# Reordering of query splits and output-projection matmuls in the stick-breaking loop, and a sample-first order with engine rebalancing in the tail projection

A Trainium2 kernel in raw Bass, reviewed for correctness before it was run.

## The reference

~~~python
import jax, jax.numpy as jnp
from jax import lax
import numpy as np
D_MODEL = 1024
BATCH = 1
SEQ = 2048
DEPTH = 1
DEC_BATCH = 1
DEC_SEQ = 32
PAST_LEN = 512
CHUNK = 64
HEAD_DIM = 64
MIX_WIDTH = D_MODEL
SB_HEADS = (MIX_WIDTH // 2) // HEAD_DIM
WIN_HEADS = (MIX_WIDTH // 2) // HEAD_DIM
WIN_KV_HEADS = 2
WIN_GROUP = WIN_HEADS // WIN_KV_HEADS
WINDOW = 128
Q_BLOCK = 128
SB_WIDTH = SB_HEADS * HEAD_DIM
WIN_WIDTH = WIN_HEADS * HEAD_DIM
WIN_KV_WIDTH = WIN_KV_HEADS * HEAD_DIM
SPLIT_SIZES = (SB_WIDTH, SB_WIDTH, SB_WIDTH, SB_WIDTH,
               WIN_WIDTH, WIN_KV_WIDTH, WIN_KV_WIDTH, WIN_WIDTH)
IN_WIDTH = sum(SPLIT_SIZES)
RMS_EPS = 1e-6
kernel_name = 'hybrid_stickbreak_swa_stream_step'
def rms_norm(x, g):
    xf = x.astype(jnp.float32)
    y = xf * lax.rsqrt(jnp.mean(xf * xf, axis=-1, keepdims=True) + RMS_EPS)
    return (y * g.astype(jnp.float32)).astype(x.dtype)
def alibi_slopes(n):
    return 2.0 ** (-8.0 * jnp.arange(1, n + 1, dtype=jnp.float32) / n)
def project(x, norm_g, w_in, q_norm_g, k_norm_g):
    B, T = x.shape[:2]
    z = rms_norm(x, norm_g) @ w_in
    offs = np.cumsum((0,) + SPLIT_SIZES)
    p = [z[..., int(offs[i]):int(offs[i + 1])] for i in range(len(SPLIT_SIZES))]
    sb_q = p[0].reshape(B, T, SB_HEADS, HEAD_DIM)
    sb_k = p[1].reshape(B, T, SB_HEADS, HEAD_DIM)
    sb_v = p[2].reshape(B, T, SB_HEADS, HEAD_DIM)
    win_q = rms_norm(p[4].reshape(B, T, WIN_HEADS, HEAD_DIM), q_norm_g)
    win_k = rms_norm(p[5].reshape(B, T, WIN_KV_HEADS, HEAD_DIM), k_norm_g)
    win_v = p[6].reshape(B, T, WIN_KV_HEADS, HEAD_DIM)
    return sb_q, sb_k, sb_v, p[3], win_q, win_k, win_v, p[7]
def combine(x, sb_o, sb_gate, win_o, win_gate, w_out):
    B, T = x.shape[:2]
    mixed = jnp.concatenate([sb_o.reshape(B, T, SB_WIDTH) * jax.nn.silu(sb_gate),
                             win_o.reshape(B, T, WIN_WIDTH) * jax.nn.silu(win_gate)], axis=-1)
    return x + mixed @ w_out
def stick_breaking(q, k, v, q_pos, k_pos):
    z = jnp.einsum('bqhd,bkhd->bhqk', q, k).astype(jnp.float32) * (HEAD_DIM ** -0.5)
    mask = k_pos[None, :] < q_pos[:, None]
    log_keep = jnp.where(mask, jax.nn.log_sigmoid(-z), 0.0)
    after = lax.cumsum(log_keep, axis=3, reverse=True) - log_keep
    w = jnp.where(mask, jnp.exp(jax.nn.log_sigmoid(z) + after), 0.0)
    return jnp.einsum('bhqk,bkhd->bqhd', w.astype(v.dtype), v)
def sb_prompt(q, k, v):
    B, S = q.shape[:2]
    nb = S // Q_BLOCK
    qb = q.reshape(B, nb, Q_BLOCK, SB_HEADS, HEAD_DIM).transpose(1, 0, 2, 3, 4)
    pos = jnp.arange(S)
    qpos = pos.reshape(nb, Q_BLOCK)
    out = lax.map(lambda a: stick_breaking(a[0], k, v, a[1], pos), (qb, qpos))
    return out.transpose(1, 0, 2, 3, 4).reshape(B, S, SB_HEADS, HEAD_DIM)
def sink_attention(q, k, v, keep, dist, slopes, sink):
    s = jnp.einsum('bnqhgd,bnkhd->bnhgqk', q, k).astype(jnp.float32) * (HEAD_DIM ** -0.5)
    s = s - slopes.reshape(WIN_KV_HEADS, WIN_GROUP)[:, :, None, None] * dist
    s = jnp.where(keep[None, :, None, None], s, -jnp.inf)
    sk = sink.astype(jnp.float32).reshape(WIN_KV_HEADS, WIN_GROUP)[:, :, None, None]
    m = jnp.maximum(jnp.max(s, axis=-1, keepdims=True), sk)
    p = jnp.exp(s - m)
    p = p / (jnp.sum(p, axis=-1, keepdims=True) + jnp.exp(sk - m))
    return jnp.einsum('bnhgqk,bnkhd->bnqhgd', p.astype(v.dtype), v)
def window_prompt(q, k, v, slopes, sink):
    B, S = q.shape[:2]
    nc = S // CHUNK
    nprev = WINDOW // CHUNK
    tk = WINDOW + CHUNK
    pad = ((0, 0), (WINDOW, 0), (0, 0), (0, 0))
    kp = jnp.pad(k, pad).reshape(B, nc + nprev, CHUNK, WIN_KV_HEADS, HEAD_DIM)
    vp = jnp.pad(v, pad).reshape(B, nc + nprev, CHUNK, WIN_KV_HEADS, HEAD_DIM)
    kb = jnp.concatenate([kp[:, i:i + nc] for i in range(nprev + 1)], axis=2)
    vb = jnp.concatenate([vp[:, i:i + nc] for i in range(nprev + 1)], axis=2)
    qc = q.reshape(B, nc, CHUNK, WIN_KV_HEADS, WIN_GROUP, HEAD_DIM)
    i = jnp.arange(CHUNK)
    j = jnp.arange(tk)
    dist = jnp.abs((j[None, :] - WINDOW) - i[:, None]).astype(jnp.float32)
    kpos = jnp.arange(nc)[:, None] * CHUNK - WINDOW + j[None, :]
    keep = jnp.broadcast_to((kpos >= 0)[:, None, :], (nc, CHUNK, tk))
    o = sink_attention(qc, kb, vb, keep, dist, slopes, sink)
    return o.reshape(B, S, WIN_HEADS, HEAD_DIM)
def window_sample(q, k_all, v_all, slopes, sink):
    B, T = q.shape[:2]
    tk = k_all.shape[1]
    tpos = (tk - T) + jnp.arange(T)
    spos = jnp.arange(tk)
    dist = jnp.abs(tpos[:, None] - spos[None, :]).astype(jnp.float32)
    keep = jnp.ones((1, T, tk), dtype=bool)
    qc = q.reshape(B, 1, T, WIN_KV_HEADS, WIN_GROUP, HEAD_DIM)
    o = sink_attention(qc, k_all[:, None], v_all[:, None], keep, dist, slopes, sink)
    return o.reshape(B, T, WIN_HEADS, HEAD_DIM)
def setup_inputs(seed: int = 0) -> dict:
    key = jax.random.key(seed)
    ks = jax.random.split(key, 13)
    f32 = jnp.float32
    return {
        'x_prompt': jax.random.normal(ks[0], (BATCH, SEQ, D_MODEL), f32),
        'x_sample': jax.random.normal(ks[1], (DEC_BATCH, DEC_SEQ, D_MODEL), f32),
        'cache_sb_k': jax.random.normal(ks[2], (DEPTH, DEC_BATCH, PAST_LEN, SB_HEADS, HEAD_DIM), f32),
        'cache_sb_v': jax.random.normal(ks[3], (DEPTH, DEC_BATCH, PAST_LEN, SB_HEADS, HEAD_DIM), f32),
        'cache_win_k': jax.random.normal(ks[4], (DEPTH, DEC_BATCH, WINDOW, WIN_KV_HEADS, HEAD_DIM), f32),
        'cache_win_v': jax.random.normal(ks[5], (DEPTH, DEC_BATCH, WINDOW, WIN_KV_HEADS, HEAD_DIM), f32),
        'norm_g': 1.0 + 0.02 * jax.random.normal(ks[6], (DEPTH, D_MODEL), f32),
        'w_in': jax.random.normal(ks[7], (DEPTH, D_MODEL, IN_WIDTH), f32) * D_MODEL ** -0.5,
        'q_norm_g': 1.0 + 0.02 * jax.random.normal(ks[8], (DEPTH, HEAD_DIM), f32),
        'k_norm_g': 1.0 + 0.02 * jax.random.normal(ks[9], (DEPTH, HEAD_DIM), f32),
        'attn_sink': 0.5 * jax.random.normal(ks[10], (DEPTH, WIN_HEADS), f32),
        'w_out': jax.random.normal(ks[11], (DEPTH, MIX_WIDTH, D_MODEL), f32) * MIX_WIDTH ** -0.5,
    }
def reference(x_prompt, x_sample, cache_sb_k, cache_sb_v, cache_win_k, cache_win_v,
              norm_g, w_in, q_norm_g, k_norm_g, attn_sink, w_out):
    slopes = alibi_slopes(WIN_HEADS)
    xp, xs = x_prompt, x_sample
    p_sbk, p_sbv, p_wk, p_wv = [], [], [], []
    s_sbk, s_sbv, s_wk, s_wv = [], [], [], []
    for l in range(DEPTH):
        sq, sk, sv, sg, wq, wk, wv, wg = project(xp, norm_g[l], w_in[l], q_norm_g[l], k_norm_g[l])
        sb_o = sb_prompt(sq, sk, sv)
        win_o = window_prompt(wq, wk, wv, slopes, attn_sink[l])
        xp = combine(xp, sb_o, sg, win_o, wg, w_out[l])
        p_sbk.append(sk)
        p_sbv.append(sv)
        p_wk.append(wk[:, -WINDOW:])
        p_wv.append(wv[:, -WINDOW:])
        sq, sk, sv, sg, wq, wk, wv, wg = project(xs, norm_g[l], w_in[l], q_norm_g[l], k_norm_g[l])
        past = cache_sb_k.shape[2]
        t_new = xs.shape[1]
        k_all = jnp.concatenate([cache_sb_k[l], sk], axis=1)
        v_all = jnp.concatenate([cache_sb_v[l], sv], axis=1)
        sb_o = stick_breaking(sq, k_all, v_all, past + jnp.arange(t_new), jnp.arange(past + t_new))
        wk_all = jnp.concatenate([cache_win_k[l], wk], axis=1)
        wv_all = jnp.concatenate([cache_win_v[l], wv], axis=1)
        win_o = window_sample(wq, wk_all, wv_all, slopes, attn_sink[l])
        xs = combine(xs, sb_o, sg, win_o, wg, w_out[l])
        s_sbk.append(sk)
        s_sbv.append(sv)
        s_wk.append(wk_all[:, -WINDOW:])
        s_wv.append(wv_all[:, -WINDOW:])
    return (xp, xs,
            jnp.stack(p_sbk), jnp.stack(p_sbv), jnp.stack(p_wk), jnp.stack(p_wv),
            jnp.stack(s_sbk), jnp.stack(s_sbv), jnp.stack(s_wk), jnp.stack(s_wv))
_drawn_inputs = setup_inputs
def setup_inputs(seed=0):
    import zlib
    import numpy as np
    out = dict(_drawn_inputs(seed))
    spreads = {}
    factors = {'norm_g': 2.708, 'q_norm_g': 8.0, 'attn_sink': 6.772}
    for name, (base, spread) in spreads.items():
        noise = np.random.default_rng([zlib.crc32(name.encode()), seed]).standard_normal(out[name].shape)
        drawn = base * np.exp(spread * noise) if base else spread * noise
        out[name] = __import__('jax').numpy.asarray(drawn.astype(out[name].dtype))
    for name, factor in factors.items():
        out[name] = (out[name] * factor).astype(out[name].dtype)
    return out
~~~

## The kernel before

This version passed the check below.

Parts that the change does not touch are left out, as marked.

~~~python
from contextlib import ExitStack
import concourse.bass as bass
from concourse import mybir
F32 = mybir.dt.float32
F32R = mybir.dt.float32r
ACT = mybir.ActivationFunctionType
ALU = mybir.AluOpType
AX = mybir.AxisListType
P = 128
T, NS, D = 2048, 32, 1024
TT = T + NS
DT = D // P
HD, HEADS, KV = 64, 8, 2
PAIRS = HEADS // 2
GROUP = HEADS // KV
SB = 512
NSB = T // SB
QB = SB // P
PAST, WINDOW = 512, 128
EPS = 1e-6
MASKED = 1e30
SCALE = HD ** -0.5
SLOPE = [2.0 ** (-8.0 * (h + 1) / HEADS) for h in range(HEADS)]
COL_Q, COL_K, COL_V, COL_G, COL_WQ, COL_WK, COL_WV, COL_WG = 0, 512, 1024, 1536, 2048, 2560, 2688, 2816
# ... lines 25 to 28 left out
def norm_stage(nc, s, ctx_x):
    with ExitStack() as ctx:
        sb = lambda name, shape, dt=F32: ctx.enter_context(nc.sbuf_tensor(name, shape, dt))
        sem = lambda name: ctx.enter_context(nc.semaphore(name))
        XB = 3
# ... lines 34 to 45 left out
        ps = [ctx.enter_context(nc.psum_tensor(f"xt{i}", [P, SB], F32)) for i in range(DT)]
# ... lines 47 to 52 left out
        GAINS = 2
        x_sb = s.x_prompt.rearrange("(s j p) d -> s p j d", p=P, j=QB)
        @block.sync
        def _(sp):
            sp.dma_start(grow[:], s.norm_g.rearrange("o (a p) -> (o a) p", p=P)).then_inc(small_in, 16)
            for half in range(2):
                sp.dma_start(qkrow[0:1, half * HD:(half + 1) * HD], s.q_norm_g).then_inc(small_in, 16)
                sp.dma_start(qkrow[1:2, half * HD:(half + 1) * HD], s.k_norm_g).then_inc(small_in, 16)
            sp.dma_start(xs_rows[:], s.x_sample).then_inc(small_in, 16)
            for t in range(NSB):
# ... lines 63 to 180 left out
def weight_parts(nc, ctx, tag, sets):
    w = Shared()
    w.raw = ctx.enter_context(nc.sbuf_tensor(f"{tag}_w_raw", [P, DT, P], F32))
    w.hi = [ctx.enter_context(nc.sbuf_tensor(f"{tag}_w_hi{n}", [P, DT, P], F32R)) for n in range(sets)]
    w.lo = [ctx.enter_context(nc.sbuf_tensor(f"{tag}_w_lo{n}", [P, DT, P], F32R)) for n in range(sets)]
    w.before = 0
    w.raw_in, w.hi_ready, w.lo_ready = (
        ctx.enter_context(nc.semaphore(f"{tag}_w_{n}")) for n in ("raw_in", "hi_ready", "lo_ready"))
# ... lines 189 to 206 left out
GROUPS = [(SB * t, SB) for t in range(NSB)] + [(T, NS)]
NG = len(GROUPS)
BANK = [0, 1, 0, 1, 2]
AHEAD = 2
def wait_bank(pe, group_free, first, t):
    back = {0: 3, 1: 3, 2: 2, 3: 2, 4: NG}[t]
    pe.wait_ge(group_free, first + t - back + 1 + AHEAD)
def window_project_stage(nc, s):
    with ExitStack() as ctx:
        sb = lambda name, shape, dt=F32: ctx.enter_context(nc.sbuf_tensor(name, shape, dt))
        sem = lambda name: ctx.enter_context(nc.semaphore(name))
# ... lines 218 to 225 left out
        bank = [ctx.enter_context(nc.psum_tensor(f"a_ps{i}", [P, SB], F32)) for i in range(5)]
# ... lines 227 to 233 left out
        QC = 4
# ... lines 235 to 272 left out
        def _(act):
# ... lines 274 to 280 left out
            def chunk(c, u, begins=False):
                first = NG * c
                for t, (t0, n) in enumerate(GROUPS):
                    m, g = first + t, (NG * u + t) % 2
                    act.wait_ge(group_ready, m + 1)
                    act.wait_ge(normed, m - 1 + AHEAD)
# ... lines 287 to 333 left out
        def _(pe):
# ... lines 335 to 338 left out
            def chunk(c, u, begins=False):
                first = NG * c
                pe.wait_ge(w.lo_ready, c + 1)
                for t, (t0, n) in enumerate(GROUPS):
                    wait_bank(pe, group_free, first, t)
                    project(pe, s, w, u % 2, bank[BANK[t]][:, 0:n], t0, n).then_inc(group_ready, 1)
                    if t or not begins:
                        sum_squares(first + t - 1, GROUPS[t - 1][1], (NG * u + t - 1) % 2)
            chunk(0, 0, begins=True)
            with pe.Fori(0, QC // 2) as i:
                chunk(2 * i + 1, 1)
                chunk(2 * i + 2, 0)
            first = NG * (QC + 1)
            pe.wait_ge(w.lo_ready, QC + 2)
            def turn_v(t, n):
                pe.wait_ge(v_raw, t + 1)
                pe.wait_ge(rooted, first + AHEAD)
                pe.wait_ge(v_rows, t)
                pe.wait_ge(v_hi, t)
# ... lines 358 to 361 left out
            for t, (t0, n) in enumerate(GROUPS):
                if t < 2:
                    wait_bank(pe, group_free, first, t)
                elif t < NSB:
                    pe.wait_ge(v_raw, t - 1)
# ... lines 367 to 369 left out
                else:
                    sum_squares(first - 1, NS, 0)
            turn_v(NG - 1, NS)
def pair_project_stage(nc, s):
    with ExitStack() as ctx:
        sb = lambda name, shape, dt=F32: ctx.enter_context(nc.sbuf_tensor(name, shape, dt))
        sem = lambda name: ctx.enter_context(nc.semaphore(name))
        K, V, Q, G, WG = range(5)
        SETS = [0, 1, 2, 0, 1]
        COLS = [COL_K, COL_V, COL_Q, COL_G, COL_WG]
        SLOTS, STEPS = 5 * NG, 2 * QB
# ... lines 381 to 400 left out
        bank = [ctx.enter_context(nc.psum_tensor(f"b_ps{i}", [P, SB], F32)) for i in range(3)]
        turned_ps = ctx.enter_context(nc.psum_tensor("b_turned", [P, SB], F32))
        score = ctx.enter_context(nc.psum_tensor("b_score", [P, GROUP, 2 * P], F32))
        pt_ps = ctx.enter_context(nc.psum_tensor("b_pt", [P, GROUP * P], F32))
        o_ps = ctx.enter_context(nc.psum_tensor("b_o", [P, GROUP * P], F32))
# ... lines 406 to 437 left out
        def _(sp):
            sp.dma_start(sink[:], s.attn_sink.to_broadcast([P, HEADS])).then_inc(sinks_in, 16)
            def load_block(b, i, j):
                sp.wait_ge(q_ready, b)
                sp.wait_ge(k_ready, b)
                for half in range(2):
                    r = slice(half * HD, (half + 1) * HD)
                    sp.dma_start(qraw[r], s.normT_q[:, :, bass.ds(P * b, P)]).then_inc(block_in, 16)
                    sp.dma_start(kraw[r], s.normT_k[:, :, bass.ds(P * b, P)]).then_inc(block_in, 16)
# ... lines 447 to 749 left out
class OutProjection:
    def __init__(self, nc, s, ctx, tag="p", weights=None, other=None):
        sb = lambda name, shape, dt=F32: ctx.enter_context(nc.sbuf_tensor(f"{tag}_{name}", shape, dt))
        sem = lambda name: ctx.enter_context(nc.semaphore(f"{tag}_{name}"))
        self.s = s
        self.o, self.gate, self.x = sb("o", [P, DT, P]), sb("gate", [P, DT, P]), sb("x", [P, D])
        self.mixed, self.y = sb("mixed", [P, DT, P]), sb("y", [P, D])
        self.m_hi, self.m_lo = sb("m_hi", [P, DT, P], F32R), sb("m_lo", [P, DT, P], F32R)
        self.gate_loaded, self.o_loaded, self.x_loaded, self.y_stored = (
            sem(name) for name in ("gate_loaded", "o_loaded", "x_loaded", "y_stored"))
# ... lines 760 to 764 left out
        self.sig, self.silu, self.mix_ready, self.hi_ready, self.lo_ready, self.summed, self.y_ready = self.counts
        self.sets = 2 if weights else 1
        bank = lambda n: ctx.enter_context(nc.psum_tensor(f"{tag}_ps{n}", [P, D // 2], F32))
        if weights:
# ... lines 769 to 775 left out
    def used(self, eng, signal, r, each=1):
        if self.sets == 1:
            eng.wait_ge(signal, each * r)
        elif r >= 2:
            eng.wait_ge(signal, each * (r - 1))
    def loads(self, r):
        return (r if self.sets == 1 else r // 2) + 1
    def raw_w(self, e):
        return self.gate[:].rearrange("p a c -> p (a c)") if e == 0 else self.x[:]
    def load_w(self, sp, n, e):
        if not (isinstance(n, int) and n == 0):
            sp.wait_ge(self.w_lo_ready, n - 1)
        sp.dma_start(self.raw_w(e), self.s.w_out[:, n, :]).then_inc(self.w_in[e], 16)
    def split_w_hi(self, act, n, e, half):
        act.wait_ge(self.w_in[e], 16 * half + 16)
        act.activation(self.w_hi[:, n, :], self.raw_w(e), ACT.Copy).then_inc(self.w_hi_ready, 1)
    def split_w_lo(self, pool, n, e):
# ... lines 793 to 808 left out
    def sigmoid(self, act, r, cols=P):
        act.wait_ge(self.gate_loaded, 16 * self.loads(r))
        self.used(act, self.lo_ready, r)
        act.activation(self.mixed[:, :, 0:cols], self.gate[:, :, 0:cols], ACT.Sigmoid).then_inc(self.sig, 1)
    def silu_gate(self, eng, r, cols=P):
        eng.wait_ge(self.sig, r + 1)
        eng.tensor_tensor(self.mixed[:, :, 0:cols], self.mixed[:, :, 0:cols], self.gate[:, :, 0:cols],
                           ALU.mult).then_inc(self.silu, 1)
    def gate_o(self, eng, r, cols=P):
        eng.wait_ge(self.silu, r + 1)
        eng.wait_ge(self.o_loaded, 16 * self.loads(r))
        eng.tensor_tensor(self.mixed[:, :, 0:cols], self.mixed[:, :, 0:cols], self.o[:, :, 0:cols],
                           ALU.mult).then_inc(self.mix_ready, 1)
    def split_hi(self, act, r, cols=P):
        act.wait_ge(self.mix_ready, r + 1)
        self.used(act, self.summed, r, 2)
        act.activation(self.m_hi[:, :, 0:cols], self.mixed[:, :, 0:cols], ACT.Copy).then_inc(self.hi_ready, 1)
    def split_lo(self, dve, r, cols=P):
        dve.wait_ge(self.hi_ready, r + 1)
        dve.tensor_tensor(self.m_lo[:, :, 0:cols], self.mixed[:, :, 0:cols], f32(self.m_hi[:, :, 0:cols]),
                          ALU.subtract).then_inc(self.lo_ready, 1)
    def products(self, pe, r, half, tiles):
        cols = slice(half * D // 2, (half + 1) * D // 2)
        if tiles[0] == 0:
            pe.wait_ge(self.lo_ready, r + 1)
            if self.sets == 1:
                pe.wait_ge(self.y_ready, 2 * r + half)
            else:
                self.used(pe, self.y_ready, r, 2)
        for dt in tiles:
            pe.matmul(self.ps[half][:], self.m_hi[:, dt, :], self.w_hi[:, dt, cols], start=(dt == 0), stop=False)
            pe.matmul(self.ps[half][:], self.m_hi[:, dt, :], self.w_lo[:, dt, cols], start=False, stop=False)
            last = pe.matmul(self.ps[half][:], self.m_lo[:, dt, :], self.w_hi[:, dt, cols], start=False,
                             stop=(dt == DT - 1))
        if tiles[-1] == DT - 1:
            last.then_inc(self.summed, 1)
    def residual(self, dve, r, half, cols=P):
        c = slice(half * D // 2, (half + 1) * D // 2)
        dve.wait_ge(self.summed, 2 * r + half + 1)
        dve.wait_ge(self.x_loaded, 16 * self.loads(r))
        dve.wait_ge(self.y_stored, 16 * (self.loads(r) - 1))
        dve.tensor_tensor(self.y[0:cols, c], self.ps[half][0:cols, :], self.x[0:cols, c], ALU.add).then_inc(self.y_ready, 1)
def stick_breaking_stage(nc, s, proj):
    with ExitStack() as ctx:
        sb = lambda name, shape, dt=F32: ctx.enter_context(nc.sbuf_tensor(name, shape, dt))
        sem = lambda name: ctx.enter_context(nc.semaphore(name))
# ... lines 855 to 866 left out
        score = [ctx.enter_context(nc.psum_tensor(f"c_score{h}", [P, SB], F32)) for h in range(2)]
        turn_ps = [ctx.enter_context(nc.psum_tensor(f"c_turn{h}", [P, SB], F32)) for h in range(QB)]
        o_ps = ctx.enter_context(nc.psum_tensor("c_o", [P, SB], F32))
# ... lines 870 to 904 left out
        TILES = {1: (4, 11, 14), 2: (2, 13, 19), 3: (1, 15, 24)}
        def projection_tiles(q, u, s):
            if q == 0:
                return []
            each = TILES[q][0]
            return [(half, n) for half in range(2) for n in range(DT)
                    if n // each == 4 * u + s - TILES[q][1 + half]]
        def residual_due(q, u, s):
            if q == 0:
                return []
            each, slots = TILES[q][0], 8 * (q + 1)
            return [half for half in range(2)
                    if min(TILES[q][1 + half] + DT // each, slots - 1) == 4 * u + s]
        def iterations(eng, body):
            for q in range(NSB):
# ... lines 920 to 923 left out
        def _(sp):
            def load_q(q, p, e, nth):
                sp.wait_ge(q_lo_ready, nth)
                n = 4 * q + p
                for half in range(2):
                    sp.dma_start(qraw[e][half * HD:(half + 1) * HD, :],
                                 s.qT_all[bass.ds(n, 1), e * HD:(e + 1) * HD, :]
                                 .rearrange("o d t -> (o d) t")).then_inc(q_in[e], 16)
# ... lines 932 to 1003 left out
        def _(pool):
# ... lines 1005 to 1016 left out
            def body(q, p, last):
                for u in range(2 * (q + 1)):
                    following, nxt = step_after(q, p, u + 1, last), step_after(q, p, u + 2, last)
                    due = q_due(q, p, u, last)
                    if following:
                        weigh(following, 1)
                        weigh(following, 2)
                    if following:
                        weigh(following, 3)
                    if due:
                        q_lo_part(due)
                    if nxt:
                        weigh(nxt, 0)
                    if not q:
                        proj.split_w_lo(pool, 2 * p + u, u)
            pool.wait_ge(start_done, 1)
            for u in range(3):
                q_lo_part(Step(0, 0, u))
            for j in range(QB):
                weigh(Step(0, 0, 0), j, initial=True)
            weigh(Step(0, 0, 1), 0, initial=True)
            iterations(pool, body)
        @block.scalar
        def _(act):
            def q_hi_part(st, between, initial=False):
                act.wait_ge(q_in[st.e], 32 * (st.head_e + 1))
                if not initial:
                    act.wait_ge(scored, 4 * (st.number - between))
                act.activation(q_hi[st.e][:], qraw[st.e][:], ACT.Copy).then_inc(q_hi_ready, 1)
            def sigmoids(st, j, initial=False):
                n = width(st, j)
                act.wait_ge(scored, 4 * st.number + j + 1)
                if not initial or j > 1:
                    act.wait_ge(scanned, 4 * st.number + j - 1)
                act.activation(keep[:, j % 2, 0:n], score[j % 2][:, 0:n], ACT.Sigmoid, scale=-SCALE)\
                   .then_inc(keep_ready, 1)
                if not initial:
                    act.wait_ge(weighted, 4 * st.number + j - 3)
                act.activation(take[:, j, 0:n], score[j % 2][:, 0:n], ACT.Sigmoid, scale=SCALE)\
                   .then_inc(take_ready, 1)
            def back_hi(st, u, n):
                act.wait_ge(turned, 4 * st.number + n + 1)
                act.wait_ge(mixed, 4 * st.number + (n - 3 if u else 0))
                c = slice(P * n if st.diagonal else 0, SB)
                act.activation(w_hi[n][:, c], turn_ps[n][:, c], ACT.Copy).then_inc(hi_ready, 1)
            def finish(st):
                act.wait_ge(mixed, 4 * st.number + 4)
                act.wait_ge(o_stored[st.e], 16 * st.head_e)
                act.activation(o_sum[st.e][HD:P, :], o_ps[HD:P, :], ACT.Copy).then_inc(o_lo_out, 1)
            def body(q, p, last):
                for u in range(2 * (q + 1)):
                    st, nxt = Step(q, p, u), step_after(q, p, u + 2, last)
                    due = q_due(q, p, u, last)
                    back_hi(st, u, 0)
                    if nxt:
                        sigmoids(nxt, 0)
                    if q >= 2 and u == 1:
                        proj.sigmoid(act, 4 * (q - 1) + p)
                    if q == 1 and u == 2:
                        proj.split_hi(act, 4 * (q - 1) + p)
                    back_hi(st, u, 1)
                    if nxt:
                        sigmoids(nxt, 1)
                    if due:
                        q_hi_part(due, due.q + 1 if due.e else q + 1)
                    back_hi(st, u, 2)
                    if nxt:
                        sigmoids(nxt, 2)
                    if q >= 2 and u == 2:
                        proj.split_hi(act, 4 * (q - 1) + p)
                    if not q:
                        proj.split_w_hi(act, 2 * p + u, u, p)
                    if u and Step(q, p, u - 1).last:
                        finish(Step(q, p, u - 1))
                    back_hi(st, u, 3)
                    if nxt:
                        sigmoids(nxt, 3)
                    if q == 1 and u == 0:
                        proj.sigmoid(act, 4 * (q - 1) + p)
                finish(st)
            act.wait_ge(start_done, 1)
            for u in range(2):
                q_hi_part(Step(0, 0, u), 0, initial=True)
            for j in range(QB):
                sigmoids(Step(0, 0, 0), j, initial=True)
            q_hi_part(Step(0, 0, 2), 1)
            for j in range(QB):
                sigmoids(Step(0, 0, 1), j)
            iterations(act, body)
        @block.vector
        def _(dve):
            def scan(st, j, initial=False):
                dve.wait_ge(keep_ready, 4 * st.number + j + 1)
                if not initial:
                    dve.wait_ge(weighted, 4 * st.number + j - 3)
                    dve.wait_ge(scanned, 4 * st.number + j - 3)
                n = width(st, j) + (0 if st.diagonal else 1)
                down = slice(n - 1, None, -1)
                above = 1.0 if st.diagonal else kept[:, j, 0:1]
                dve.tensor_tensor_scan(kept[:, j, down], keep[:, j % 2, down], keep[:, j % 2, down], above,
                                       ALU.mult, ALU.bypass).then_inc(scanned, 1)
            def back_lo(st, n):
                dve.wait_ge(hi_ready, 4 * st.number + n + 1)
                c = slice(P * n if st.diagonal else 0, SB)
                dve.tensor_tensor(w_lo[n][:, c], turn_ps[n][:, c], f32(w_hi[n][:, c]),
                                  ALU.subtract).then_inc(lo_ready, 1)
            def finish(st):
# ... lines 1124 to 1126 left out
            def body(q, p, last):
                r = 4 * (q - 1) + p
                for u in range(2 * (q + 1)):
                    st, following, nxt = Step(q, p, u), step_after(q, p, u + 1, last), step_after(q, p, u + 2, last)
                    for n in range(QB):
# ... lines 1132 to 1138 left out
                        if q and (u, n) == ((1, 1) if q == 1 else (1, 3)):
                            proj.silu_gate(dve, r)
                        if q and (u, n) == ((1, 3) if q == 1 else (2, 1)):
                            proj.gate_o(dve, r)
                        if q and (u, n) == ((2, 1) if q == 1 else (2, 3)):
                            proj.split_lo(dve, r)
                        for half in residual_due(q, u, n):
                            proj.residual(dve, r, half)
                finish(st)
            dve.memset(keep[:], 1.0)
# ... lines 1149 to 1156 left out
        def _(pe):
            def front(st, j, first=False):
                if not first or j > 1:
                    pe.wait_ge(take_ready, 4 * st.number + j - 1)
                if j == 0:
                    if st.diagonal:
                        pe.wait_ge(q_lo_ready, st.head + 1)
                        pe.wait_ge(k_in[st.e], 16 * st.loads)
                    elif st.slot == st.q:
                        pe.wait_ge(new_slot_in[st.q], 64)
                n = width(st, j)
                out, keys = score[j % 2][:, 0:n], k[st.e][:, st.slot, 0:n]
                pe.matmul(out, q_hi[st.e][:, P * j:P * j + P], keys, start=True, stop=False)
                last = pe.matmul(out, q_lo[st.e][:, P * j:P * j + P], keys, start=False, stop=not st.diagonal)
                if st.diagonal:
                    last = pe.matmul(score[j % 2][:, n - P:n], s.ident_r[:], s.causal_r[:], start=False, stop=True)
                last.then_inc(scored, 1)
            def turn(st, u, n):
                if n == 0:
                    pe.wait_ge(weighted, 4 * st.number + 4)
                if u:
                    pe.wait_ge(lo_ready, 4 * st.number + n - 3)
                for j in range(n if st.diagonal else 0, QB):
                    last = pe.transpose(turn_ps[n][:, j * P:(j + 1) * P],
                                        weight[:, st.par, j, n * P:(n + 1) * P], s.ident[:])
                last.then_inc(turned, 1)
            def mix(st, n):
                pe.wait_ge(lo_ready, 4 * st.number + n + 1)
                if n == 0 and st.diagonal:
                    pe.wait_ge(o_ready, st.head)
                if n == 0 and st.diagonal:
                    pe.wait_ge(v_in[st.e], 16 * st.loads)
                c = slice(P * n if st.diagonal else 0, SB)
                end = st.last and n == QB - 1
                pe.matmul(o_ps[:, c], v[st.e][:, st.slot, n, :], w_hi[n][:, c],
                          start=(st.diagonal and n == 0), stop=False)
                pe.matmul(o_ps[:, c], v[st.e][:, st.slot, n, :], w_lo[n][:, c],
                          start=False, stop=end).then_inc(mixed, 1)
            def body(q, p, last):
                for u in range(2 * (q + 1)):
                    st, nxt = Step(q, p, u), step_after(q, p, u + 2, last)
                    for n in range(QB):
                        late = n == 3 and u and Step(q, p, u - 1).last
                        turn(st, u, n)
                        if nxt:
                            front(nxt, n)
                        if n < 3 and u:
                            mix(Step(q, p, u - 1), n + 1)
                        if n == 3 and not late:
                            mix(st, 0)
                        if late:
                            mix(st, 0)
                        for half, tile in projection_tiles(q, u, n):
                            proj.products(pe, 4 * (q - 1) + p, half, [tile])
                for n in range(1, QB):
                    mix(st, n)
            pe.wait_ge(start_done, 1)
            for u in range(2):
                for j in range(QB):
                    front(Step(0, 0, u), j, first=(u == 0))
            iterations(pe, body)
def sample_stage(nc, s):
    with ExitStack() as ctx:
        sb = lambda name, shape, dt=F32: ctx.enter_context(nc.sbuf_tensor(name, shape, dt))
        sem = lambda name: ctx.enter_context(nc.semaphore(name))
        PB = PAST // P
        NK = PAST + NS
        krows, vrows = sb("s_krows", [P, PB, HEADS * HD]), sb("s_vrows", [P, PB, HEADS * HD])
        vnew = sb("s_vnew", [NS, HEADS * HD])
        kT = sb("s_kT", [P, PAIRS, NK])
        qblk = sb("s_qblk", [P, PAIRS, P])
        mask = sb("s_mask", [P, NS])
        znew = sb("s_znew", [P, 2, NS])
        take, keep = sb("s_take", [P, 2, NK]), sb("s_keep", [P, 2, NK])
        kept = sb("s_kept", [P, 2, NK + 1])
        wT = sb("s_wT", [P, 2, PB + 1, P])
        oT = sb("s_oT", [P, PAIRS, NS])
        wk_rows, wv_rows, wv_new = sb("s_wk_rows", [P, P]), sb("s_wv_rows", [P, P]), sb("s_wv_new", [NS, P])
        wkT_last = sb("s_wkT_last", [P, P])
        wkT = sb("s_wkT", [P, WINDOW + NS])
        wq = sb("s_wq", [P, KV, P])
        out_rows, out_new = sb("s_out_rows", [P, P]), sb("s_out_new", [NS, P])
        dist = sb("s_dist", [NS, WINDOW + NS])
        prob = sb("s_prob", [P, KV, WINDOW + NS])
        probT, probT_new = sb("s_probT", [P, KV * P]), sb("s_probT_new", [NS, KV * P])
        sinks = sb("s_sinks", [P, HEADS])
        o_win = sb("s_o_win", [P, P])
        sink, neg_sink, neg_max, shift, sink_in, total, sink_e, denom, inv = (
            sb("s_" + n, [P, KV]) for n in ("sink", "neg_sink", "neg_max", "shift", "sink_in", "total",
                                            "sink_e", "denom", "inv"))
        turn = [ctx.enter_context(nc.psum_tensor(f"s_turn{c}", [P, SB], F32)) for c in range(PAIRS)]
        z = [ctx.enter_context(nc.psum_tensor(f"s_z{g}", [P, SB], F32)) for g in range(2)]
        z_new = ctx.enter_context(nc.psum_tensor("s_z_new", [P, SB], F32))
        win = ctx.enter_context(nc.psum_tensor("s_win", [P, SB], F32))
        cleared, k_in, v_in, q_in, w_in = (sem("s_" + n) for n in ("cleared", "k_in", "v_in", "q_in", "w_in"))
        k_turned, kT_ready, mask_ready, scored, znew_ready, take_ready = (
# ... lines 1253 to 1409 left out
            pe.wait_ge(q_in, 5 * 16)
            for g in range(2):
                for c in range(2):
                    pe.matmul(z[g][:], qblk[:, 2 * g + c], kT[:, 2 * g + c, 0:PAST], start=(c == 0), stop=(c == 1))
                for c in range(2):
                    last = pe.matmul(z_new[:, g * NS:(g + 1) * NS], qblk[:, 2 * g + c], kT[:, 2 * g + c, PAST:],
                                     start=(c == 0), stop=(c == 1))
                last.then_inc(scored, 1)
            pe.wait_ge(win_ready, 3)
            pe.wait_ge(znew_ready, 2)
            for g in range(KV):
                col = P + g * (WINDOW + NS)
                pe.matmul(z_new[:, col:col + WINDOW + NS], wq[:, g], wkT[:], start=True, stop=True).then_inc(win_scored, 1)
            for g in range(2):
                pe.wait_ge(weighted, g + 1)
                for b in range(PB):
                    pe.transpose(turn[g][:, b * P:(b + 1) * P], take[:, g, b * P:(b + 1) * P], s.ident[:])
                pe.transpose(turn[2 + g][0:NS, 0:P], take[:, g, PAST:], s.ident[:]).then_inc(w_turned, 1)
            pe.wait_ge(prob_ready, 3)
            for g in range(KV):
                pe.transpose(win[:, g * P:(g + 1) * P], prob[:, g, 0:WINDOW], s.ident[:])
                last = pe.transpose(win[0:NS, (KV + g) * P:(KV + g + 1) * P], prob[:, g, WINDOW:], s.ident[:])
            last.then_inc(prob_turned, 1)
            pe.wait_ge(v_in, 4 * 16)
            pe.wait_ge(take_ready, 4)
            for c in range(PAIRS):
                g = c // 2
                pe.wait_ge(wT_ready, 2 * g + 2)
                out = z[0][:, P * c:P * (c + 1)]
                for b in range(PB):
                    pe.matmul(out, vrows[:, b, c * P:(c + 1) * P], wT[:, g, b, :], start=(b == 0), stop=False)
                pe.matmul(out, vnew[:, c * P:(c + 1) * P], wT[0:NS, g, PB, :], start=False, stop=True).then_inc(o_done, 1)
            pe.wait_ge(probT_ready, 2)
            for g in range(KV):
                cols = slice(g * P, (g + 1) * P)
                pe.matmul(z[1][:, cols], wv_rows[:], probT[:, cols], start=True, stop=False)
                pe.matmul(z[1][:, cols], wv_new[:], probT_new[:, cols], start=False, stop=True).then_inc(win_done, 1)
def tail_stage(nc, s, weights):
    with ExitStack() as ctx:
        sets = [OutProjection(nc, s, ctx, "t0", weights)]
        sets.append(OutProjection(nc, s, ctx, "t1", weights, other=sets[0]))
        first = PAIRS * (NSB - 1)
        turns = [(sets[n % 2], n, first + n, P if first + n < T // P else NS) for n in range(QB + 1)]
        block = ctx.enter_context(nc.Block())
        @block.sync
        def _(sp):
            def load(proj, n, row, cols):
                t0 = P * row
                proj.used(sp, proj.mix_ready, n)
                sp.dma_start(proj.gate[:, :, 0:cols], s.gateT_all[:, :, t0:t0 + cols])\
                  .then_inc(proj.gate_loaded, 16)
                sp.dma_start(proj.o[:, :, 0:cols], s.oT_all[:, :, t0:t0 + cols]).then_inc(proj.o_loaded, 16)
            def load_x(proj, n, row, cols):
                proj.used(sp, proj.y_ready, n, 2)
                src = s.x_prompt[P * row:P * row + cols, :] if cols == P else s.x_sample
                sp.dma_start(proj.x[0:cols, :], src).then_inc(proj.x_loaded, 16)
            load(*turns[0])
            load(*turns[1])
            load_x(*turns[0])
            load_x(*turns[1])
            for i, (proj, n, row, cols) in enumerate(turns):
                if i + 2 < len(turns):
                    load(*turns[i + 2])
                sp.wait_ge(proj.y_ready, 2 * n + 2)
                dst = s.y_prompt[P * row:P * row + cols, :] if cols == P else s.y_sample
                sp.dma_start(dst, proj.y[0:cols, :]).then_inc(proj.y_stored, 16)
                if i + 2 < len(turns):
                    load_x(*turns[i + 2])
            sp.wait_ge(sets[0].y_stored, 16 * 3)
            sp.wait_ge(sets[1].y_stored, 16 * 2)
        @block.gpsimd
        def _(pool):
            for proj, n, row, cols in turns:
                proj.silu_gate(pool, n, cols)
                proj.gate_o(pool, n, cols)
        @block.scalar
        def _(act):
            for i, (proj, n, row, cols) in enumerate(turns):
                if i == 0:
                    proj.sigmoid(act, n, cols)
                if i + 1 < len(turns):
                    turns[i + 1][0].sigmoid(act, turns[i + 1][1], turns[i + 1][3])
                proj.split_hi(act, n, cols)
        @block.vector
        def _(dve):
            for i, (proj, n, row, cols) in enumerate(turns):
                if i == 0:
                    proj.split_lo(dve, n, cols)
                if i + 1 < len(turns):
                    turns[i + 1][0].split_lo(dve, turns[i + 1][1], turns[i + 1][3])
                proj.residual(dve, n, 0, cols)
                proj.residual(dve, n, 1, cols)
        @block.tensor
        def _(pe):
            for proj, n, row, cols in turns:
                proj.products(pe, n, 0, range(DT))
                proj.products(pe, n, 1, range(DT))
INPUTS = ["x_prompt", "x_sample", "cache_sb_k", "cache_sb_v", "cache_win_k", "cache_win_v",
          "norm_g", "w_in", "q_norm_g", "k_norm_g", "attn_sink", "w_out"]
OUTPUTS = [("y_prompt", (1, T, D)), ("y_sample", (1, NS, D)),
           ("sb_k_prompt", (1, 1, T, HEADS, HD)), ("sb_v_prompt", (1, 1, T, HEADS, HD)),
           ("win_k_prompt", (1, 1, WINDOW, KV, HD)), ("win_v_prompt", (1, 1, WINDOW, KV, HD)),
           ("sb_k_sample", (1, 1, NS, HEADS, HD)), ("sb_v_sample", (1, 1, NS, HEADS, HD)),
           ("win_k_sample", (1, 1, WINDOW, KV, HD)), ("win_v_sample", (1, 1, WINDOW, KV, HD))]
def build(nc, args, stages=99):
    s = Shared()
    s.x_prompt = args["x_prompt"].rearrange("b t d -> (b t) d")
    s.x_sample = args["x_sample"].rearrange("b t d -> (b t) d")
    s.norm_g, s.q_norm_g, s.k_norm_g, s.attn_sink = (args[n] for n in ("norm_g", "q_norm_g", "k_norm_g", "attn_sink"))
    s.w_in = args["w_in"].rearrange("o (a p) n -> (o p) a n", p=P)
    dram = lambda name, shape, dt=F32: nc.dram_tensor(name, shape, dt, kind="Internal").ap()
    s.normT = dram("normT", [5, P, TT])
    s.win_v_rows = dram("win_v_rows", [TT, P])
    s.win_v_parts = dram("win_v_parts", [NSB, P, QB * KV * P])
    s.normT_q = s.normT[0:PAIRS].rearrange("c (e d) t -> d (c e) t", d=HD)
    s.normT_k = s.normT[PAIRS].rearrange("(g d) t -> d g t", d=HD)
    s.qT = dram("qT", [NSB, PAIRS, P, SB])
    s.qT_sample = dram("qT_sample", [PAIRS, P, NS])
    s.kT_sample = dram("kT_sample", [PAIRS, P, NS])
    s.gateT = dram("gateT", [DT, P, TT])
    s.oT = dram("oT", [DT, P, TT])
    s.oT_win = s.oT[PAIRS:DT].rearrange("(g c) (e d) t -> g d (c e) t", g=KV, d=HD)
    s.k_parts = dram("k_parts", [NSB, HEADS, P, SB])
    s.v_parts = dram("v_parts", [NSB, HEADS, P, SB])
    s.sb_k_rows, s.sb_v_rows = (args[n].rearrange("o b (s j p) h d -> s p (o b j) (h d)", p=P, j=QB)
                                for n in ("sb_k_prompt", "sb_v_prompt"))
    s.sb_k_sample, s.sb_v_sample = (args[n].rearrange("o b t h d -> (o b t) (h d)") for n in ("sb_k_sample", "sb_v_sample"))
    s.w_out = args["w_out"].rearrange("o (a p) n -> (o p) a n", p=P)
    s.oT_all, s.gateT_all = s.oT.rearrange("a p t -> p a t"), s.gateT.rearrange("a p t -> p a t")
    s.y_prompt, s.y_sample = (args[n].rearrange("b t d -> (b t) d") for n in ("y_prompt", "y_sample"))
# ... lines 1540 to 1547 left out
    with ExitStack() as ctx:
        keep = lambda name, shape, dt=F32: ctx.enter_context(nc.sbuf_tensor(name, shape, dt))
# ... lines 1550 to 1557 left out
        s.dist_ready = ctx.enter_context(nc.semaphore("dist_ready"))
        with ExitStack() as ctx_x:
            s.XH = ctx_x.enter_context(nc.sbuf_tensor("XH", [P, DT, TT], F32R))
            s.XL = ctx_x.enter_context(nc.sbuf_tensor("XL", [P, DT, TT], F32R))
# ... lines 1562 to 1576 left out
def kernel(x_prompt, x_sample, cache_sb_k, cache_sb_v, cache_win_k, cache_win_v, norm_g, w_in,
# ... lines 1578 to 1584 left out
    args = {n: nc.dram_tensor(f"in_{n}", a.shape, F32, kind="ExternalInput").ap() for n, a in arrays.items()}
    args.update({n: nc.dram_tensor(f"out_{n}", shape, F32, kind="ExternalOutput").ap() for n, shape in OUTPUTS})
# ... lines 1587 to 1590 left out
~~~

## The change

In the stick-breaking loop, the scalar engine now splits the next head's queries one sub-step earlier. The tensor engine issues its share of the output projection ahead of the mixing matmuls, so that it has work while the weight split is under way. The tail stage now starts with the short 32-row sample turn, so its pipeline fills from a small load. The vector engine takes that turn's gating itself and clears the unused columns of the split operands, leaving the GPSIMD engine to start directly on the first full turn.

~~~diff
--- before.py
+++ after.py
@@ -1069,17 +1069,17 @@
                     due = q_due(q, p, u, last)
                     back_hi(st, u, 0)
                     if nxt:
                         sigmoids(nxt, 0)
+                    if due:
+                        q_hi_part(due, due.q + 1 if due.e else q + 1)
                     if q >= 2 and u == 1:
                         proj.sigmoid(act, 4 * (q - 1) + p)
                     if q == 1 and u == 2:
                         proj.split_hi(act, 4 * (q - 1) + p)
                     back_hi(st, u, 1)
                     if nxt:
                         sigmoids(nxt, 1)
-                    if due:
-                        q_hi_part(due, due.q + 1 if due.e else q + 1)
                     back_hi(st, u, 2)
                     if nxt:
                         sigmoids(nxt, 2)
                     if q >= 2 and u == 2:
@@ -1199,16 +1199,16 @@
                         late = n == 3 and u and Step(q, p, u - 1).last
                         turn(st, u, n)
                         if nxt:
                             front(nxt, n)
+                        for half, tile in projection_tiles(q, u, n):
+                            proj.products(pe, 4 * (q - 1) + p, half, [tile])
                         if n < 3 and u:
                             mix(Step(q, p, u - 1), n + 1)
                         if n == 3 and not late:
                             mix(st, 0)
                         if late:
                             mix(st, 0)
-                        for half, tile in projection_tiles(q, u, n):
-                            proj.products(pe, 4 * (q - 1) + p, half, [tile])
                 for n in range(1, QB):
                     mix(st, n)
             pe.wait_ge(start_done, 1)
             for u in range(2):
@@ -1448,9 +1448,9 @@
     with ExitStack() as ctx:
         sets = [OutProjection(nc, s, ctx, "t0", weights)]
         sets.append(OutProjection(nc, s, ctx, "t1", weights, other=sets[0]))
         first = PAIRS * (NSB - 1)
-        turns = [(sets[n % 2], n, first + n, P if first + n < T // P else NS) for n in range(QB + 1)]
+        turns = [(sets[0], 0, T // P, NS)] + [(sets[n % 2], n, first + n - 1, P) for n in range(1, QB + 1)]
         block = ctx.enter_context(nc.Block())
         @block.sync
         def _(sp):
             def load(proj, n, row, cols):
@@ -1478,9 +1478,9 @@
             sp.wait_ge(sets[0].y_stored, 16 * 3)
             sp.wait_ge(sets[1].y_stored, 16 * 2)
         @block.gpsimd
         def _(pool):
-            for proj, n, row, cols in turns:
+            for proj, n, row, cols in turns[1:]:
                 proj.silu_gate(pool, n, cols)
                 proj.gate_o(pool, n, cols)
         @block.scalar
         def _(act):
@@ -1493,8 +1493,12 @@
         @block.vector
         def _(dve):
             for i, (proj, n, row, cols) in enumerate(turns):
                 if i == 0:
+                    dve.memset(f32(proj.m_hi[:]), 0.0)
+                    dve.memset(f32(proj.m_lo[:]), 0.0)
+                    proj.silu_gate(dve, n, cols)
+                    proj.gate_o(dve, n, cols)
                     proj.split_lo(dve, n, cols)
                 if i + 1 < len(turns):
                     turns[i + 1][0].split_lo(dve, turns[i + 1][1], turns[i + 1][3])
                 proj.residual(dve, n, 0, cols)
~~~

## The check

The check is the build for the chip, then a run in the instruction-level simulator with its race detector on. The run must end, and the outputs must be finite and agree with the reference within bounds. The ways it can end:

A. it passes
B. a data race: two accesses to the same memory (SBUF, PSUM or DRAM) that nothing orders, a PSUM bank conflict among them
C. a semaphore race: a wait that different increments can meet, or an increment or clear that is not ordered with a wait and can change what the wait sees
D. deadlock or hang: instructions wait on each other for ever, whether the build finds the cycle, the simulator stops, or the run times out
E. NaN or inf turns up in an output or on the way
F. wrong values: finite, but they differ from the reference by more than the check allows
G. a read of memory that was never written or still holds another tile's data, or an access out of bounds
H. the build refuses the kernel: no space, an operand or instruction that the hardware rules do not allow, or a check of the builder such as low-precision accumulation
I. the chip stops the program with an error

## The review, before the run

**Query split moved up (scalar engine).** `q_hi_part` waits for `scored >= 4*(st.number - between)`. If, as the initial calls suggest, the due step is n+3 at iteration n, the tightest case is q = 0 with `between` = 1, which needs 4(n+2). `sigmoids(nxt, 0)` just before it already waited for 4(n+2)+1, so this wait is free. The `q_in` wait now precedes `back_hi(st, u, 1)` and `sigmoids(nxt, 1)`. The load waits for the previous same-parity head's `q_lo_ready`, signalled iterations earlier. Part of the sync queue's order is not shown, but a cycle would need that load to sit behind something only these two calls enable. `q_lo_part` still follows `q_hi_ready`. Safe.

**Projection ahead of `mix` (tensor engine).** Only tile 0 waits.
- q=1: half 0 starts at slot 11 (u=2, n=3) and needs `split_lo` from DVE slot (2,1). Half 1 starts at slot 14 and needs the residual from (3,1).
- q=2: slot 13 needs `split_lo` from (2,3), and slot 19 needs the residual from (4,1).
- q=3: slot 15 needs (2,3), and slot 24 needs the residual from (5,3).

In each case the `mixed` values that the scalar engine's `back_hi` needs come from earlier tensor-engine slots, so no cycle forms. `products` waits for `y_ready` before reusing its PSUM output. `o_ps` is a separate tensor, so interleaving the groups is harmless.

**Tail shapes and data.** Row 16 gives t0 = 2048 with 32 columns, and rows 12 to 15 follow. Set 0 still has three stores and set 1 two, matching the final waits. Columns 32 to 127 of `m_hi` and `m_lo` would be unwritten at turn 0. The two memsets cover them and precede `silu_gate` in vector order; no `mix_ready` increment can come before that `silu_gate`, so they also precede `split_hi` and `split_lo`. Only `ps[0:32]` is read. The memsets write through an `f32` view of an F32R tile, a small build risk.

**Tail semaphores: the place that deserves least trust.** Both sets share `sig`, `silu`, `mix_ready` and the other names in `self.counts`. This follows from the indices: turn 1 is set 1's first, yet `silu_gate` waits for `sig >= r + 1` = 2, and `used` counts turns globally. Before the change, GPSIMD alone incremented `silu` and `mix_ready`, so value n+1 meant turn n was finished. Now the vector engine adds the increment for turn 0 and GPSIMD adds those for turns 1 to 4.

Does anything hold GPSIMD's turn 1 behind the vector engine's turn 0?
- `silu_gate(pool, 1)` waits only for `sig >= 2`. The scalar engine runs sigmoid 0, sigmoid 1, then `split_hi` 0, so `sig` = 2 needs nothing from the vector engine.
- GPSIMD can therefore raise `silu` to 1 first. The vector engine's `gate_o(0)` waits for `silu >= 1`, which that increment can meet. This wait protects a read of `mixed` just written on the same engine; the Trainium skill (VectorE: DVE Perf Modes) says program order alone does not make such a read safe.
- `gate_o(pool, 1)` waits for `silu >= 2`, so it follows `silu_gate(0)`, but nothing orders it after `gate_o(0)`. It can raise `mix_ready` to 1 first.
- `split_hi(act, 0)` waits for `mix_ready >= 1` and could then read set 0's `mixed` before `gate_o(0)` has written it.
- The sync engine's `load(*turns[2])` calls `used(sp, mix_ready, 2)`, also `>= 1`. It could overwrite set 0's `gate` and `o` while the vector engine still reads `o`.

The likely timing favours the vector engine, whose turn 0 is 256 elements wide per partition against 1024 for turn 1, so values would probably come out right. No semaphore enforces this. The race detector should object to two engines incrementing one counter with no order against a wait for value 1. A separate counter pair for turn 0, or a GPSIMD wait for `mix_ready >= 1` before turn 1, would close it.

**Numerics.** No arithmetic changes apart from zeros in unread rows.

Chances: A 7%, B 8%, C 78%, D 2%, E 1%, F 1%, G 1%, H 2%, I 0%.

Forecast: C

## The result

The version failed with a semaphore race.

~~~text
SemaphoreRace: Pool (I-12683) increments semaphore 244:t0_silu from 1 to 2 and is not ordered after DVE (I-12737)'s wait for it >= 1, which can be met by DVE (I-12735) (incremented it to 1) and also by this update: on hardware the wait may pass after either.
~~~

## The repair

A later version passed the same check. Against the failing version:

~~~diff
--- before.py
+++ after.py
@@ -1473,37 +1473,35 @@
                 sp.wait_ge(proj.y_ready, 2 * n + 2)
                 dst = s.y_prompt[P * row:P * row + cols, :] if cols == P else s.y_sample
                 sp.dma_start(dst, proj.y[0:cols, :]).then_inc(proj.y_stored, 16)
                 if i + 2 < len(turns):
                     load_x(*turns[i + 2])
             sp.wait_ge(sets[0].y_stored, 16 * 3)
             sp.wait_ge(sets[1].y_stored, 16 * 2)
         @block.gpsimd
         def _(pool):
-            for proj, n, row, cols in turns[1:]:
+            pool.memset(f32(sets[0].m_hi[:]), 0.0)
+            pool.memset(f32(sets[0].m_lo[:]), 0.0)
+            for proj, n, row, cols in turns:
                 proj.silu_gate(pool, n, cols)
                 proj.gate_o(pool, n, cols)
         @block.scalar
         def _(act):
             for i, (proj, n, row, cols) in enumerate(turns):
                 if i == 0:
                     proj.sigmoid(act, n, cols)
                 if i + 1 < len(turns):
                     turns[i + 1][0].sigmoid(act, turns[i + 1][1], turns[i + 1][3])
                 proj.split_hi(act, n, cols)
         @block.vector
         def _(dve):
             for i, (proj, n, row, cols) in enumerate(turns):
                 if i == 0:
-                    dve.memset(f32(proj.m_hi[:]), 0.0)
-                    dve.memset(f32(proj.m_lo[:]), 0.0)
-                    proj.silu_gate(dve, n, cols)
-                    proj.gate_o(dve, n, cols)
                     proj.split_lo(dve, n, cols)
                 if i + 1 < len(turns):
                     turns[i + 1][0].split_lo(dve, turns[i + 1][1], turns[i + 1][3])
                 proj.residual(dve, n, 0, cols)
                 proj.residual(dve, n, 1, cols)
         @block.tensor
         def _(pe):
             for proj, n, row, cols in turns:
                 proj.products(pe, n, 0, range(DT))
~~~

## Which parts matter

Each of these was run through the same check:

- only the part of the repair at lines 1482 to 1482 (from `for proj, n, row, cols in turns[1:]:`) of the failing version: failed with a data race ("RaceCondition: Single-core race (core 0) / WRITE(t0_m_hi) without proper synchronization with prior op WRITE(t0_m_hi) which is Pool instruction #450, but this WRITE is only synchronized with Pool instructions through #449. / Prior Instruction I-12682 :  PL Memset out=[dt.float32@t0_m_hi_set:[[1024, 128], [1, 1024]]] mode=Const constant=0 ")
- only the part of the repair at lines 1497 to 1500 (from `dve.memset(f32(proj.m_hi[:]), 0.0)`) of the failing version: deadlocked ("DeadlockException: Deadlock detected! / simulate(): machine quiescent with 43 timeline(s) still parked — deadlock: /   core 0 I-12654: parked on SemWait { wait: SyncWait { sync_type: semaphore, id: 245, ant_name: Some("t0_mix_ready"), wait_mode: sem_ge_imm, wait_value: Some(1), wait_reg: None }, receive_overhead_ns: 0 }")

## Why

**The fault.** The failing version divides one counter pair between two engines. `proj.silu_gate(dve, n, cols)` and `proj.gate_o(dve, n, cols)` do turn 0 on DVE. `for proj, n, row, cols in turns[1:]:` leaves turns 1 to 4 to Pool. Both projection sets use the same `silu`: turn 1 belongs to set `t1`, yet the tool shows Pool's increment landing on `t0_silu`.

**How the message arises.**
- ACT runs sigmoid 0 and then sigmoid 1, which brings `sig` to 2 without any help from DVE.
- Pool's first instruction that touches the counters is `silu_gate` for turn 1. It waits only for `sig >= 2`, and then increments `silu`.
- DVE's `silu_gate` for turn 0 waits for `sig >= 1` and increments `silu`. DVE's `gate_o` for turn 0 then waits for `silu >= 1`.
- No line orders Pool's increment after that wait. In the simulated run DVE came first (0 to 1) and Pool second (1 to 2).
- DVE increments `silu` only once, so the update from 1 to 2 after DVE's is Pool's first, in turn 1. Had it come first, it would have met DVE's wait.

By the code, `mix_ready` has the same weakness. Pool's `gate_o` for turn 1 needs `silu >= 2` but does not follow DVE's `gate_o` for turn 0. ACT's `split_hi` for turn 0 and the sync engine's load for turn 2 both wait for `mix_ready >= 1`. The check stopped before reporting on that counter.

**The repair.** Pool loops over all of `turns` again, and DVE's gating of turn 0 is deleted. Pool is then the only engine that increments `silu` and `mix_ready`, so value n+1 again means that turn n is finished. This removes the cause and does not merely silence the check.

The part runs show that neither part of the repair suffices alone.
- Pool's part alone leaves DVE's four lines in place, so `t0_m_hi` is cleared on two engines. The check reports a write not ordered after Pool's memset. The later writer is not named. DVE's memset, which has no wait in this block, fits. This run stopped before showing whether a semaphore race remained.
- The deletion alone leaves nobody to do turn 0. Pool's `silu_gate` for turn 1 raises `silu` to 1. Its `gate_o` for turn 1 then waits for 2, and the next increment is Pool's own turn 2, later in its code. `mix_ready` stays at 0. The parked wait for 1 fits both ACT's `split_hi` and the sync engine's load; the text does not say which it is.

**The moved memsets.** They still fill columns 32 to 127 for the full-width products. They belong on the engine that gates turn 0, because `split_hi` writes `m_hi` after that engine's `mix_ready` increment. If they stayed on DVE while Pool did the gating, nothing would order DVE's clear of `m_hi` before ACT's write. That version was not run.

**Not involved.** The earlier `q_hi_part`, the projection matmuls placed before `mix`, and the sample-first `turns` list are untouched by the repair, and the repaired version passed with them.

## On a chip

It could do harm if Pool's turn 1 finished its first multiply before DVE's turn 0: DVE's `gate_o` could then read `mixed` while its own preceding write was still landing, which the Trainium skill's page "VectorE: DVE Perf Modes" says program order does not prevent. By the code, an early `mix_ready` could also let ACT split a tile that DVE's `gate_o` has not finished, or let the sync engine overwrite `o` while DVE still reads it; DVE's read of `gate` is over by then, because Pool's `gate_o` for turn 1 waits for `silu >= 2`. The tool says that on hardware the wait may pass after either increment; in the simulated run DVE came first, and nothing shows how often a chip would reverse the order.

## The review in hindsight

The review forecast C and named the mechanism. The step that decided it was asking whether anything holds Pool's turn 1 behind DVE's turn 0, and tracing `sig >= 2` to ACT alone. It then found the exact wait in the message: "The vector engine's `gate_o(0)` waits for `silu >= 1`, which that increment can meet."

It also inferred that the sets share counters although part of the constructor is left out. The message's `t0_silu` confirms this.

One proposed cure is less certain than it sounds: "a GPSIMD wait for `mix_ready >= 1` before turn 1, would close it". That wait orders Pool's `silu` increment after DVE's wait. But `mix_ready` would still be incremented by two engines, with ACT and the sync engine waiting for 1. Value 1 would then always come from DVE, yet no run shows whether the checker accepts it.

Clearing the moved `q_hi_part` and the reordered projection matmuls agrees with the repaired version, which keeps both and passes.

## What to carry to other kernels

When one trip of a loop moves to another engine, list every counter that the loop increments and ask which engine raises it to each value. A wait for "at least n+1" that is taken to mean "turn n is done", while later turns can also raise the counter to meet it, relies on the increments coming in turn order, as they did here while Pool alone made them; with two engines, such a later turn's increment must be ordered after the earlier turn's, and DMAs need this check even when one engine issues them, because they need not complete in order. Move initialising writes together with the work whose signal orders them: clearing one tile on two engines raised a data race here, and dropping the moved turn without restoring the loop deadlocked.
